# A change to a kernel

A Trainium2 kernel in Tile. Each change is traced through the code before it is run; then its result is given, and at the end why.

## The inputs

From the reference program:

~~~python
D_MODEL = 1024
BATCH = 1
SEQ = 1024
DEPTH = 1
ATTN_HEADS = 8
ATTN_KV_HEADS = 2
ATTN_HEAD_DIM = 64
ATTN_GROUP = ATTN_HEADS // ATTN_KV_HEADS
WINDOW = 128
ATTN_BLOCK = WINDOW
ATTN_Q_WIDTH = ATTN_HEADS * ATTN_HEAD_DIM
ATTN_KV_WIDTH = ATTN_KV_HEADS * ATTN_HEAD_DIM
MLSTM_HEADS = 4
MLSTM_QK_DIM = 64
MLSTM_V_DIM = 128
MLSTM_QK_WIDTH = MLSTM_HEADS * MLSTM_QK_DIM
MLSTM_V_WIDTH = MLSTM_HEADS * MLSTM_V_DIM
MLSTM_CHUNK = 128
CONV_WIDTH = 4
D_FF = -(-(8 * D_MODEL) // (3 * 256)) * 256
NORM_EPS = 1e-6
SPLIT_SIZES = (ATTN_Q_WIDTH, ATTN_KV_WIDTH, ATTN_KV_WIDTH,
               2 * MLSTM_QK_WIDTH, MLSTM_V_WIDTH,
               MLSTM_V_WIDTH, MLSTM_HEADS, MLSTM_HEADS,
               D_MODEL, D_MODEL)
IN_WIDTH = sum(SPLIT_SIZES)
kernel_name = "hybrid_swa_sink_alibi_mlstm_gated_swiglu"
_drawn_inputs = setup_inputs
def setup_inputs(seed: int = 0) -> dict:
    key = jax.random.key(seed)
    ks = jax.random.split(key, 20)
    f32 = jnp.float32
    def nrm(k, shape, scale):
        return jax.random.normal(k, shape, f32) * scale
    return {
        "x": nrm(ks[0], (BATCH, SEQ, D_MODEL), 1.0),
        "norm1_g": 1.0 + nrm(ks[1], (DEPTH, D_MODEL), 0.02),
        "w_in": nrm(ks[2], (DEPTH, D_MODEL, IN_WIDTH), D_MODEL ** -0.5),
        "conv_w": nrm(ks[3], (DEPTH, CONV_WIDTH, 2 * MLSTM_QK_WIDTH), CONV_WIDTH ** -0.5),
        "conv_b": nrm(ks[4], (DEPTH, 2 * MLSTM_QK_WIDTH), 0.01),
        "i_bias": nrm(ks[5], (DEPTH, MLSTM_HEADS), 0.1),
        "f_bias": jnp.linspace(3.0, 6.0, MLSTM_HEADS, dtype=f32)[None, :] + nrm(ks[6], (DEPTH, MLSTM_HEADS), 0.1),
        "mlstm_norm_g": 1.0 + nrm(ks[7], (DEPTH, MLSTM_V_WIDTH), 0.02),
        "attn_sinks": nrm(ks[8], (DEPTH, ATTN_HEADS), 0.5),
        "w_attn_branch": nrm(ks[9], (DEPTH, ATTN_Q_WIDTH, D_MODEL), ATTN_Q_WIDTH ** -0.5),
        "w_mlstm_branch": nrm(ks[10], (DEPTH, MLSTM_V_WIDTH, D_MODEL), MLSTM_V_WIDTH ** -0.5),
        "w_out": nrm(ks[11], (DEPTH, D_MODEL, D_MODEL), D_MODEL ** -0.5),
        "norm2_g": 1.0 + nrm(ks[12], (DEPTH, D_MODEL), 0.02),
        "w_ffn_gate": nrm(ks[13], (DEPTH, D_MODEL, D_FF), D_MODEL ** -0.5),
        "w_ffn_up": nrm(ks[14], (DEPTH, D_MODEL, D_FF), D_MODEL ** -0.5),
        "w_ffn_down": nrm(ks[15], (DEPTH, D_FF, D_MODEL), D_FF ** -0.5),
        "final_norm_g": 1.0 + nrm(ks[16], (D_MODEL,), 0.02),
    }
def setup_inputs(seed=0):
    import zlib
    import numpy as np
    out = dict(_drawn_inputs(seed))
    spreads = {}
    factors = {'norm1_g': 3.939,
     'conv_b': 30.729,
     'i_bias': 64.0,
     'mlstm_norm_g': 8.0,
     'attn_sinks': 32.361,
     'norm2_g': 4.062,
     'final_norm_g': 8.167}
    for name, (base, spread) in spreads.items():
        noise = np.random.default_rng([zlib.crc32(name.encode()), seed]).standard_normal(out[name].shape)
        drawn = base * np.exp(spread * noise) if base else spread * noise
        out[name] = __import__('jax').numpy.asarray(drawn.astype(out[name].dtype))
    for name, factor in factors.items():
        out[name] = (out[name] * factor).astype(out[name].dtype)
    return out
~~~

## The kernel

This version passes the check below. Parts that the changes do not touch are left out, as marked.

~~~python
from contextlib import ExitStack
import numpy as np
import concourse.bass as bass
import concourse.tile as tile
from concourse import mybir
from concourse._compat import with_exitstack
F32 = mybir.dt.float32
F32R = mybir.dt.float32r
AF = mybir.ActivationFunctionType
ALU = mybir.AluOpType
PSUM = bass.MemoryType.PSUM
P = 128
S = 1024
D = 1024
FF = 2816
KD = D // P
NF = FF // P
NT = S // P
HALF = 512
EPS = 1e-6
BIG = 3.0e38
BF16 = mybir.dt.bfloat16
C_G1, C_G2, C_G3, C_GM, C_CW, C_CB, C_SINK, C_IB, C_FB, C_SEL, C_HM, C_END = 0, 8, 16, 24, 28, 44, 48, 56, 57, 58, 66, 70
@with_exitstack
def hybrid_block(ctx, tc, xT, xt, par, g3row, cst, abias, w_fm, w_mv, w_br, w_pr, w_dn, out):
    nc = tc.nc
    V, A, G, T = nc.vector, nc.scalar, nc.gpsimd, nc.tensor
    NB, NX = 37, 1032
    cp = ctx.enter_context(tc.tile_pool(name="cp", bufs=1))
    sb = ctx.enter_context(tc.tile_pool(name="sb", bufs=1))
    wp = ctx.enter_context(tc.tile_pool(name="wp", bufs=1))
    wk = ctx.enter_context(tc.tile_pool(name="wk", bufs=3))
    sm = ctx.enter_context(tc.tile_pool(name="sm", bufs=2))
    dr = ctx.enter_context(tc.tile_pool(name="dr", bufs=1, space=bass.MemoryType.DRAM))
    pm = ctx.enter_context(tc.tile_pool(name="pm", bufs=3, space=PSUM))
    ph_a = ExitStack()
    pa = ph_a.enter_context(tc.tile_pool(name="pa", bufs=2, space=PSUM))
    ph_0 = ExitStack()
    p0 = ph_0.enter_context(tc.tile_pool(name="p0", bufs=6))
    def blk(name, dtype=F32, n=1024):
        return sb.tile([P, n], dtype, name=name, tag="blk", bufs=NB)
    def work(name, dtype=F32):
        return wk.tile([P, HALF], dtype, name=name, tag="wk", bufs=3)
    def mm_ps():
        return pm.tile([P, HALF], F32, name="mm", tag="mm", bufs=3)
    def sc_ps():
        return pa.tile([P, HALF], F32, name="sc", tag="sc", bufs=2)
    def tp_ps():
        return pa.tile([P, HALF], F32, name="tp", tag="tp", bufs=2)
    def po_ps():
        return pa.tile([P, HALF], F32, name="po", tag="po", bufs=1)
    lo_eng = [V]
    def split(hi, lo, src, eng=V):
        A.activation(hi, src, AF.Copy)
        eng.tensor_tensor(lo, src, hi.bitcast(F32), ALU.subtract)
    def weights(src, nk, w=P):
        return weights_split(weights_load(src, nk * w), nk, w)
    def weights_load(src, n):
        raw = wp.tile([P, n], F32, name="wraw", tag="wraw", bufs=2)
        nc.sync.dma_start(out=raw, in_=src)
        return raw
    def weights_split(raw, nk, w=P, parts_at=None):
# ... lines 63 to 65 left out
        def part(c):
            hi = wp.tile([P, per * w], F32R, name="whi", tag="whi", bufs=5)
            lo = wp.tile([P, per * w], F32R, name="wlo", tag="wlo", bufs=5)
            split(hi, lo, raw[:, c:c + per * w], lo_eng[0])
            parts.append((hi, lo))
        for c in range(0, n, per * w):
            part(c) if parts_at is None else parts_at.append(lambda c=c: part(c))
        def at(k):
            hi, lo = parts[k // per]
            o = (k % per) * w
            return hi[:, o:o + w], lo[:, o:o + w]
        return at
    def product(ps, terms, between=None):
        n = len(terms)
        for i, (ah, al, bh, bl) in enumerate(terms):
            T.matmul(ps, ah, bh, start=(i == 0), stop=False)
            T.matmul(ps, ah, bl, start=False, stop=False)
            T.matmul(ps, al, bh, start=False, stop=(i == n - 1))
            if i == 1 and between:
                between()
    def hs(h):
        return slice(h * HALF, (h + 1) * HALF)
    def proj(wt, act, nk, h, ps=None, between=None):
        ps = mm_ps() if ps is None else ps
        product(ps, [wt(k) + act(k, h) for k in range(nk)], between)
        return ps
    def pv2(b):
        return b.rearrange("p (h t) -> p h t", h=2)
    prm = cp.tile([P, C_END], F32, name="prm")
    nc.sync.dma_start(out=prm, in_=par)
    ones = cp.tile([P, P], F32, name="ones")
    V.memset(ones, 1.0)
    nhalf = cp.tile([P, 8], F32, name="nhalf")
    V.memset(nhalf, -0.5)
    idn = cp.tile([P, P], F32, name="idn")
    msk = cp.tile([P, P], F32, name="msk")
    selr = cp.tile([64, 8], F32R, name="selr")
    nsink = cp.tile([P, 8], F32, name="nsink")
    Rt = cp.tile([P, S], F32, name="Rt")
    rstd1 = cp.tile([P, NT], F32, name="rstd1")
    def rstd_of(dst, ss, n, nt):
        V.tensor_scalar(dst[:, :nt], ss, 1.0 / n, EPS, ALU.mult, ALU.add)
        G.tensor_tensor(dst[:, :nt], dst[:, :nt], nhalf[:, :nt], ALU.pow)
    def rows_of(dst, rs, c0, ps):
        for t in range(4):
            T.matmul(ps[:, t * P:(t + 1) * P], rs[:, c0 + t:c0 + t + 1].to_broadcast([P, P]), idn, start=True, stop=True)
        A.activation(dst, ps, AF.Copy)
    ones_r = cp.tile([P, P], F32R, name="ones_r")
    A.activation(ones_r, ones, AF.Copy)
    warm = po_ps()
    for _ in range(6):
        T.matmul(warm, ones_r, ones_r[:, 0:1].to_broadcast([P, HALF]), start=True, stop=True)
    u, wq = [], [None] * 4
    xrs = [p0.tile([P, S], F32, name="xr", tag="x", bufs=6) for k in range(4)]
    wr = [wp.tile([P, 1024], F32, name="wraw", tag="wraw", bufs=2) for i in range(2)]
    def load(dst, src, *halves):
        for h in halves or (None,):
            c = slice(0, 1024) if h is None else hs(h)
            nc.sync.dma_start(out=dst[:, c], in_=src[:, c])
# ... lines 125 to 136 left out
    for k in range(KD):
# ... lines 138 to 140 left out
        for h, c in enumerate((hs(0), hs(1)) if k < 2 else (slice(0, S),)):
            A.activation(h_[:, c], xr[:, c], AF.Copy, scale=g)
            V.scalar_tensor_tensor(l_[:, c], xr[:, c], g, h_[:, c].bitcast(F32), ALU.mult, ALU.subtract)
            if k == 0:
                todo[h][0]()
# ... lines 146 to 148 left out
        if k + 4 < KD:
            xr = p0.tile([P, S], F32, name="xr", tag="x", bufs=6)
# ... lines 151 to 156 left out
    ss1 = sm.tile([P, 8], F32, name="ss1", bufs=1)
    for t in range(NT):
        x_ = p0.tile([P, S], F32, name="xt", tag="x", bufs=6)
# ... lines 160 to 171 left out
    for i in range(4):
        wt = wq[i] or weights(w_fm[i], KD)
        for h in range(2):
            if i == 3 and h == 1:
                continue
            qps.append(proj(wt, u_, KD, h, banks[2 * i + h]()))
# ... lines 178 to 188 left out
    for h in range(2):
        ps = proj(wt, u_, KD, h)
        kf = work("kf")
        V.tensor_tensor(kf, ps, Rt[:, hs(h)], ALU.mult)
        for g in range(2):
            rows, rest = slice(g * 64, g * 64 + 64), slice(64 - g * 64, 128 - g * 64)
            kh, kl = khl[g][0][:, hs(h)], khl[g][1][:, hs(h)]
            A.activation(kh[rows], kf[rows], AF.Copy)
            A.activation(kh[rest], kf[rows], AF.Copy)
            V.tensor_tensor(kl[rows], kf[rows], kh[rows].bitcast(F32), ALU.subtract)
            V.tensor_copy(kl[rest], kl[rows].bitcast(F32))
    wt = weights(w_fm[5], KD)
    vT = blk("vT")
    vhl = []
    for h in range(2):
        ps = proj(wt, u_, KD, h)
        A.activation(vT[:, hs(h)], ps, AF.Copy)
    def v_tokens(h):
        pt = tp_ps()
# ... lines 208 to 211 left out
        for t in range(4):
            i = h * 4 + t
            A.activation(vf[:, t * P:(t + 1) * P], pt[:, t * P:(t + 1) * P], AF.Copy, scale=rstd1[:, i:i + 1])
        v_ = blk("vhl", F32R).rearrange("p (a b d) -> p a b d", a=8, b=2)
        vf = vf.rearrange("p (a d) -> p a d", a=8)
# ... lines 217 to 219 left out
    ab = sb.tile([P, 2048], BF16, name="ab", tag="blk", bufs=NB)
# ... lines 221 to 224 left out
    pA = ph_a1.enter_context(tc.tile_pool(name="pA", bufs=2))
    o = [[None, None], [None, None]]
    st_a = {}
    def attn_a(n, g):
# ... lines 229 to 232 left out
        sv = pA.tile([P, 4, 256], F32, name="s", bufs=2)
        mx = sm.tile([P, 4], F32, name="mx")
        qs = pA.tile([P, 4, P], F32R, name="qs", bufs=2)
        for p in range(2):
            src, d = pv2(qT[half][p])[rows, :, pos:pos + P], slice(2 * p, 2 * p + 2)
            A.activation(qs[rows, d], src, AF.Copy)
            G.tensor_tensor(qs[rest, d], src, qs[rows, d].bitcast(F32), ALU.subtract)
        for p in range(2):
            ps = sc_ps()
# ... lines 242 to 251 left out
        nm = sm.tile([P, 4], F32, name="nm")
        V.scalar_tensor_tensor(nm, mx, -1.0, nsink[:, sk], ALU.mult, ALU.min)
        es = sm.tile([P, 4], F32, name="es")
        V.tensor_tensor(es, nm, nsink[:, sk], ALU.subtract)
        den = sm.tile([P, 4], F32, name="den")
        for hh in range(4):
            A.activation(sv[:, hh, c0:256], sv[:, hh, c0:256], AF.Exp, bias=nm[:, hh:hh + 1], scale=1.0,
                         accum_out=den[:, hh:hh + 1])
        A.activation(es, es, AF.Exp)
# ... lines 261 to 265 left out
    def attn_b(n, g):
# ... lines 267 to 269 left out
        sv = st_a.pop((n, g))
        if g == 0 and n % 4 == 0:
            for p in range(2):
                o[half][p] = blk("o")
        pts = {}
        for kb in range(k0, 2):
# ... lines 276 to 278 left out
            hi = pA.tile([P, HALF], F32R, name="pth", bufs=3)
            lo = pA.tile([P, HALF], F32R, name="ptl", bufs=3)
# ... lines 281 to 283 left out
    def attn_c(n, g):
# ... lines 285 to 289 left out
        for kb in range(k0, 2):
            i = n - 1 + kb
            for e in range(2):
                T.matmul(po, vhl[i // 4][:, (i % 4) * 2 + g], pts[kb][e], start=(kb == k0 and e == 0), stop=(kb == 1 and e == 1))
        ot = pA.tile([64, HALF], F32, name="ot", bufs=1)
        A.activation(ot, po[64:128], AF.Copy)
        for p in range(2):
            V.tensor_tensor(pv2(o[half][p])[rows, :, pos:pos + P], pv2(po[0:64, p * 256:(p + 1) * 256]),
                            pv2(ot[:, p * 256:(p + 1) * 256]), ALU.add)
    qk = [[None, None], [None, None]]
    def conv_items():
        for i in range(4):
            wt = weights(w_fm[6 + i], KD)
            cr = blk("cr")
            for h in range(2):
# ... lines 305 to 312 left out
                for j in range(2, -1, -1):
                    lag = 3 - j
                    z0 = lag if h == 0 else 0
                    dst = acc if j else res
                    if j == 0 and z0:
                        V.tensor_copy(res[:, 0:z0], acc[:, 0:z0])
                    V.scalar_tensor_tensor(dst[:, z0:], cr[:, h * HALF + z0 - lag:(h + 1) * HALF - lag], cw(j),
                                           acc[:, z0:], ALU.mult, ALU.add)
                yield
    gt = cp.tile([P, 64], F32, name="gt")
    vbv = []
    def mv_items():
        for grp in range(2):
# ... lines 326 to 328 left out
            for t in range(NT):
                if grp == 0 and t % 2 == 0:
                    vbv.append(blk("vb", F32, NX).rearrange("p (c h v) -> p c h v", c=2, h=4))
                ps = mm_ps()
# ... lines 333 to 338 left out
                vd = vbv[t // 2][:, t % 2, grp * 2:grp * 2 + 2]
                A.activation(vd[:, :, 0:128], pv2(ps[:, 0:256]), AF.Copy, scale=rstd1[:, t:t + 1])
                V.tensor_scalar(vd[:, :, 128], ps[:, 0:2], 1.0, 1.0, ALU.max, ALU.min)
                V.tensor_scalar(gt[:, grp * 32 + t * 4:grp * 32 + t * 4 + 4], ps[:, 256:260], rstd1[:, t:t + 1], None, ALU.mult)
                yield
    def silu_qk():
        for i in range(4):
            for h in range(2):
                r = pv2(qk[i // 2][h])[:, i % 2]
                A.activation(r, r, AF.Silu, bias=prm[:, C_CB + i:C_CB + i + 1])
    def run(it, n=1):
        for _ in range(n):
            next(it, None)
    def gate(dst, wt, h, sigmoid=True):
        ps = proj(wt, u_, KD, h)
        V.tensor_tensor(dst, ps, Rt[:, hs(h)], ALU.mult)
        if sigmoid:
            A.activation(dst, dst, AF.Sigmoid)
    gad = dr.tile([KD, P, S], F32, name="gad")
    gmd = dr.tile([KD, P, S], F32, name="gmd")
    od = dr.tile([2, 2, P, S], F32, name="od")
    def ga_items():
        for j in range(KD):
            wt = weights(w_fm[10 + j], KD)
            ga = blk("ga")
            for h in range(2):
                gate(ga[:, hs(h)], wt, h, False)
                if h:
                    nc.sync.dma_start(out=gad[j], in_=ga)
                yield
# ... lines 369 to 385 left out
    nmub = cp.tile([64, HALF], F32R, name="nmub")
    nmu = cp.tile([32, P], F32, name="nmu")
    gtok = cp.tile([P, 160], F32, name="gtok")
    def gates():
# ... lines 390 to 398 left out
        A.activation(na, na, AF.Ln, bias=1.0)
        V.scalar_tensor_tensor(lf, f_, 0.0, na, ALU.min, ALU.subtract)
        yield
        gw = pA.tile([P, NX], F32, name="gw", tag="Y", bufs=2)[:, 0:1024].rearrange("p (a t) -> p a t", a=8)
        z, wi, enm, wst, mu, b_, cz = (gw[r32, a, :] for a in range(7))
        V.tensor_tensor_scan(b_, ones[r32, :], lf, 0.0, ALU.mult, ALU.add)
        V.tensor_tensor(z, ip, b_, ALU.subtract)
        V.tensor_tensor_scan(cz, z, z, -BIG, ALU.max, ALU.max)
        yield
# ... lines 408 to 410 left out
        row = sm.tile([1, 64], F32, name="row", bufs=1)
        V.tensor_copy(row, pc[0:1, 0:64])
        mpr = sm.tile([1, 36], F32, name="mpr", bufs=1)
# ... lines 414 to 421 left out
        mp = sm.tile([32, 1], F32, name="mp", bufs=1)
        V.tensor_copy(mp, pc2[r32, 0:1])
        V.tensor_scalar(mu, cz, mp, None, ALU.max)
        V.tensor_scalar(nmu, mu, -1.0, None, ALU.mult)
        A.activation(wi, mu, AF.Exp, bias=mp, scale=-1.0)
        V.tensor_tensor(na, b_, mu, ALU.add)
        A.activation(enm, na, AF.Exp, scale=-1.0)
        A.activation(wst, z, AF.Exp, bias=nmu[:, P - 1:P], scale=1.0)
        V.tensor_scalar(wst, wst, 0.125, None, ALU.mult)
        spread = work("spread")[r32].rearrange("p (h t) -> p h t", h=4)
        V.tensor_tensor(spread, nmu.unsqueeze(1).to_broadcast([32, 4, P]),
                        prm[r32, C_HM:C_HM + 4].unsqueeze(2).to_broadcast([32, 4, P]), ALU.mult)
        nv = nmub.rearrange("p (h t) -> p h t", h=4)
        A.activation(nv[0:32], spread, AF.Copy)
        V.tensor_tensor(nv[32:64], spread, nv[0:32].bitcast(F32), ALU.subtract)
        dg = sm.tile([32, 32], F32, name="dg", bufs=1)
        V.tensor_scalar(dg, idn[r32, r32], wi[:, P - 1:P], None, ALU.mult)
# ... lines 439 to 442 left out
        T.matmul(pt[:, 128:160], ones[r32, :], dg, start=True, stop=True)
        V.tensor_copy(gtok, pt[:, 0:160])
        yield
    tz, twi, tenm, tws, tdec = (gtok[:, a * 32:(a + 1) * 32] for a in range(5))
    hT = [None] * 4
    st_m, C = {}, [None]
    def hd(c, w, h):
        return pv2(qk[w][c // 4])[(h % 2) * 64:(h % 2) * 64 + 64, h // 2, (c % 4) * P:(c % 4 + 1) * P]
    def col(c, t_, h):
        return t_[:, c * 4 + h:c * 4 + h + 1]
    def slot(h):
        i = (h % 2) * 2 + h // 2
        return slice(i * P, (i + 1) * P)
    def ml_a(c):
        pw = mm_ps()
        T.matmul(pw, selr[:, c:c + 1].to_broadcast([64, P]), nmub, start=True, stop=True)
        x_ = pA.tile([P, NX], F32, name="wsw", tag="X", bufs=2)
# ... lines 460 to 462 left out
        for h in range(4):
            A.activation(w_[:, slot(h)], w_[:, slot(h)], AF.Exp, bias=col(c, tz, h), scale=1.0)
        for e in range(2):
            psc = sc_ps()
# ... lines 467 to 472 left out
        if c < NT - 1:
# ... lines 474 to 476 left out
            kw = pA.tile([P, 256], F32, name="kw", bufs=2)
# ... lines 478 to 480 left out
    def ml_b(c):
        sw, kw = st_m.pop(c)
        vc = vbv[c // 2][:, c % 2]
        y_ = pA.tile([P, NX], F32, name="num", tag="Y", bufs=2)
# ... lines 485 to 487 left out
        if c > 0:
            for e in range(2):
# ... lines 490 to 493 left out
                for i in range(2):
                    A.activation(num[:, 2 * i + e], pqv[:, i], AF.Copy, scale=col(c, twi, 2 * i + e))
        if c < NT - 1:
            Cn = pA.tile([P, 2, 129], F32, name="C", bufs=2)
# ... lines 498 to 518 left out
        den = sm.tile([P, 4], F32, name="mden")
# ... lines 520 to 522 left out
        ssq = sm.tile([P, 4], F32, name="mss")
        for h in range(4):
            A.activation(hn[:, h * P:(h + 1) * P], num[:, h, 0:128], AF.Square, scale=den[:, h:h + 1],
                         accum_out=ssq[:, h:h + 1])
        rstd_of(ssq, ssq, 128, 4)
# ... lines 528 to 531 left out
    def ml_c(c):
        hn = st_m.pop((c, 1))
        if c % 2 == 0:
            hT[c // 2] = blk("hT")
        ph = po_ps()
        for h in range(4):
            T.transpose(ph[:, h * P:(h + 1) * P], hn[:, h * P:(h + 1) * P], idn)
        A.activation(hT[c // 2].rearrange("p (h t) -> p h t", h=4)[:, :, (c % 2) * P:(c % 2 + 1) * P],
                     ph.rearrange("p (h t) -> p h t", h=4), AF.Copy)
    gates_ = gates()
    run(gates_)
# ... lines 543 to 548 left out
    pA = ph_a.enter_context(tc.tile_pool(name="pA2", bufs=2))
# ... lines 550 to 552 left out
    PG, PO, PF, PN = 0, 6, 10, 10 + 2 * NP2
    ORDER = (1, 6, 5, 7, 2, 3, 4)
    LA = 4
    def halves(t):
        return t if isinstance(t, list) else (t[:, 0:HALF], t[:, HALF:1024])
    def first_two(n0, *steps):
        return [(n, i) for i2 in steps for n in (n0, n0 + 1) for i in i2]
    SEQ = first_two(PG, (1,), (2,), (5,), (6, 7), (3, 4)) + [(n, i) for n in range(PG + 2, PO) for i in ORDER]
    NSG = len(SEQ)
# ... lines 562 to 565 left out
    def z_of(n):
        return fz["u" if n < PO else "m" if n < PF else "f"]
    def operand_sum(i, kt, R):
        (z11, z12), (z21, z22) = halves(R[2 * kt]), halves(R[2 * kt + 1])
        if i <= 3:
            return {1: z11, 2: z21, 3: z22}[i]
        dst, a, b, op = {5: (z11, z11, z12, ALU.subtract), 6: (z11, z22, z11, ALU.add),
                         7: (z12, z12, z22, ALU.subtract), 4: (z21, z21, z11, ALU.subtract)}[i]
        (V if kt % 2 else G).tensor_tensor(dst, a, b, op)
        return dst
    def operand_split(w, i, kt, src):
        z = blk("z" + w, F32R)
        split(z[:, 0:HALF], z[:, HALF:1024], src)
        fz[w][i, kt] = halves(z)
    def operand(w, i, kt, R):
        operand_split(w, i, kt, operand_sum(i, kt, R))
# ... lines 582 to 584 left out
    U_ = {}
    def u_load(kt, late=False):
        for k in (2 * kt, 2 * kt + 1):
            scale = prm[:, C_G1 + k:C_G1 + k + 1]
            if late:
                U_[k] = [work("xz"), work("xz") if k == 2 * kt else half("xz", "hs", 3)]
                for h in range(2):
                    nc.sync.dma_start(out=U_[k][h], in_=xT[k, :, hs(h)])
                    A.activation(U_[k][h], U_[k][h], AF.Copy, scale=scale)
            else:
                U_[k] = blk("xz")
                nc.sync.dma_start(out=U_[k], in_=xT[k])
                G.tensor_scalar(U_[k], U_[k], scale, 1.0, ALU.mult, ALU.mult)
    ml_a(0)
    run(gai)
    pieces, at_ = [], {}
    def u_piece(kt, done_, next_):
        if done_:
            operand_split("u", done_, kt, at_[done_, kt])
        if next_:
            at_[next_, kt] = operand_sum(next_, kt, U_)
# ... lines 606 to 623 left out
    pb = ctx.enter_context(tc.tile_pool(name="pb", bufs=1, space=PSUM))
    pC = ctx.enter_context(tc.tile_pool(name="pC", bufs=1))
    def half(name, tag, bufs):
        return pC.tile([P, HALF], F32, name=name, tag=tag, bufs=bufs)
    def ev_(name):
        return half(name, "ev", 7)
    n_mm = [0]
    def mm_ps():
        n_mm[0] += 1
        return bank(n_mm[0] % 2, 0)
    def st_ps():
        return pb.tile([P, HALF], F32, name="st", tag="st", bufs=2)
    def bank(s, i):
        if i == 3:
            return st_ps()
        if s == 0:
            return pm.tile([P, HALF], F32, name="mm", tag="mm", bufs=3)
        return pb.tile([P, HALF], F32, name="mb", tag="mb", bufs=3)
    raws, hl, sums = {}, {}, {}
    def load_pair(n):
        if n in raws or n >= PN:
            return
        r = [wp.tile([P, 1024], F32, name="wraw", tag="wraw", bufs=2)]
        odd = n < PO and n % 2
        r.append([half("wr2", "hs", 3), half("wr2", "hs", 3)] if odd else blk("wr2"))
        for i in range(2):
            if odd and i:
                for k in range(2):
                    nc.sync.dma_start(out=r[i][k], in_=w_pr[n, i, :, hs(k)])
# ... lines 653 to 655 left out
    def prep(g):
        n, i = SEQ[g]
        if (n, i) in ((PO, 4), (PO + 1, 4)):
            load_pair(n + 2)
        elif i == 6 and n + 1 not in (PG + 1, PF + 1) and not PO <= n + 1 <= PF:
            load_pair(n + 1)
        x11, x12, x21, x22 = raws[n]
        def s_(k, a, b):
            sums[n, k] = half("s_", "ws", 4)
            G.tensor_tensor(sums[n, k], a, b, ALU.add)
        if i in (5, 6) and (n, 5) not in sums:
            s_(5, x21, x22)
        if i == 6:
            s_(6, sums[n, 5], x11)
        elif i == 7:
            s_(7, x11, x21)
        elif i == 3:
            s_(3, x12, sums[n, 6])
        src = {1: x11, 2: x12, 4: x22}
        hi = wp.tile([P, HALF], F32R, name="whi", tag="whi", bufs=5)
        lo = wp.tile([P, HALF], F32R, name="wlo", tag="wlo", bufs=5)
        split(hi, lo, src[i] if i in src else sums[n, i])
        hl[n, i] = (hi, lo)
    def three(ps, xh, xl, zh, zl, start, stop, more):
        T.matmul(ps, xh, zh, start=start, stop=False, skip_group_check=more)
        T.matmul(ps, xh, zl, start=False, stop=False, skip_group_check=more)
        T.matmul(ps, xl, zh, start=False, stop=stop, skip_group_check=more)
    def seven(ps, n, i, more=False):
        hi, lo = hl.pop((n, i))
        z = z_of(n)
        for kt in range(4):
            c = slice(kt * P, (kt + 1) * P)
            zh, zl = z[i, kt]
            three(ps, hi[:, c], lo[:, c], zh, zl, kt == 0 and not more, kt == 3, more)
    bks, evs = {}, {}
    def product7(n, i, dst, out):
        s = n % 2
        b, e = bks.setdefault(n, {}), evs.setdefault(n, {})
        k = {1: 0, 2: 0, 6: 1, 7: 2, 4: 2, 5: 3, 3: 3}[i]
        more = i in (2, 3, 4)
        if not more:
            b[k] = bank(s, k)
        seven(b[k], n, i, more)
        if i == 1:
            e["v"] = ev_("v")
            A.activation(e["v"], b[0], AF.Copy)
        elif i == 6:
            V.tensor_tensor(e["v"], b[1], e["v"], ALU.subtract)
        elif i == 5:
            e["d5"] = ev_("d5")
            A.activation(e["d5"], b[3], AF.Copy)
        elif i == 7:
            e["w"] = ev_("w")
            V.tensor_tensor(e["w"], b[2], e["v"], ALU.add)
            G.tensor_tensor(e["w"], e["w"], e["d5"], ALU.subtract)
            out(n, 3, e["w"])
        elif i == 2:
            out(n, 0, b[0])
        else:
            ij = 1 if i == 3 else 2
            c = dst(n, ij)
            V.tensor_tensor(c, b[k], e["v"], ALU.subtract if i == 3 else ALU.add)
            out(n, ij, c)
    late = []
    def out_gate(n, ij, c):
        j, h = 2 * n + ij // 2, ij % 2
        dst = c if ij else ev_("c")
        (V if ij in (0, 1) else G).tensor_tensor(dst, c, Rt[:, hs(h)], ALU.mult)
        late.append(lambda: sig_gate(dst, j, h))
    def sig_gate(dst, j, h):
        A.activation(dst, dst, AF.Sigmoid)
        if j >= 4:
            late.append(lambda: nc.sync.dma_start(out=gmd[j - 4, :, hs(h)], in_=dst))
            return
        for q in range(2):
            t = hT[h * 2 + q][:, j * 256:(j + 1) * 256]
            V.scalar_tensor_tensor(t, t, prm[:, C_GM + j:C_GM + j + 1], dst[:, q * 256:(q + 1) * 256], ALU.mult, ALU.mult)
    load_pair(PG)
    u_load(2, True)
    load_pair(PG + 1)
    prep(0)
    prep(1)
    todo_u = [lambda i=i, kt=kt: operand("u", i, kt, U_) for kt in (2, 3) for i in (5, 6, 7, 4)]
    for t in todo_u[:4]:
        t()
    prep(2)
    prep(3)
    u_load(3, True)
    todo_u = todo_u[4:]
    os_, hs_, mg, gmv, wt_y = {}, {}, {}, {}, {}
    def load_o(h, p):
        os_[h, p] = blk("o")
        nc.sync.dma_start(out=os_[h, p], in_=od[h, p])
    def split_o(h, p):
        hi, lo = blk("oh", F32R), blk("ol", F32R)
        split(hi, lo, os_[h, p])
        os_[h, p] = (pv2(hi), pv2(lo))
    def load_g(j):
        for d, src, nm in ((mg, gad, "mg"), (gmv, gmd, "gv")):
            d[j] = blk(nm)
            nc.sync.dma_start(out=d[j], in_=src[j])
    for g in range(NSG):
        n, i = SEQ[g]
        if g + LA < NSG:
            prep(g + LA)
        if g in (0, 1, 3, 8):
            todo_u.pop(0)()
        now = late[:]
        product7(n, i, lambda n, ij: ev_("c"), out_gate)
        for f_ in now:
            late.remove(f_)
            f_()
        if n == PO - 1:
            if i == 1:
                for h in range(2):
                    for p in range(2):
                        load_o(h, p)
                load_g(0)
            elif i in (5, 7, 2, 3):
                k = (5, 7, 2, 3).index(i)
                split_o(k // 2, k % 2)
                if i == 2:
                    wt_y[0] = weights(w_br[0], 4)
    while late:
        late.pop(0)()
    for h in range(2):
        for p in range(2):
            hi, lo = (pv2(blk("hh", F32R)), pv2(blk("hl", F32R)))
            hs_[h, p] = hi, lo
            for q in range(2):
                c = slice(q * 256, (q + 1) * 256)
                split(hi[:, :, c], lo[:, :, c], pv2(hT[h * 2 + q][:, p * HALF:(p + 1) * HALF]))
    o_ = lambda k, h: tuple(b[:, k % 2] for b in os_[h, k // 2])
    h_ = lambda k, h: tuple(b[:, k % 2] for b in hs_[h, k // 2])
    for j in range(KD):
        if j + 1 < KD:
            load_g(j + 1)
        wt = wt_y.get(j) or weights(w_br[j], 4)
        wy = weights(w_br[8 + j], 4)
        if j == KD - 1:
            load_pair(PO)
            load_pair(PO + 1)
            prep(NSG)
            prep(NSG + 1)
        A.activation(mg[j], mg[j], AF.Sigmoid)
        if j % 2:
            for i in (1, 5):
                operand("m", i, j // 2, mg)
        for h in range(2):
            ps = proj(wt, o_, 4, h)
            V.tensor_tensor(mg[j][:, hs(h)], ps, mg[j][:, hs(h)], ALU.mult)
        for h in range(2):
            ps = proj(wy, h_, 4, h)
            V.tensor_tensor(gmv[j][:, hs(h)], ps, gmv[j][:, hs(h)], ALU.mult)
            G.tensor_tensor(mg[j][:, hs(h)], gmv[j][:, hs(h)], mg[j][:, hs(h)], ALU.add)
    x2d = dr.tile([NT, P, D], F32, name="x2d")
    hd_ = dr.tile([7, NP2, P, HALF], F32, name="hd_")
    ss2 = cp.tile([P, NT, KD], F32, name="ss2")
    rstd2 = cp.tile([P, 8], F32, name="rstd2")
    F_, xres, later = {}, {}, []
    def to_tokens(xc, j, h):
        pt = bank(j // 2 % 2, 0)
        for t in range(4):
            T.transpose(pt[:, t * P:(t + 1) * P], xc[:, t * P:(t + 1) * P], idn)
        x_, junk = work("x2"), gtok[:, 0:P]
        for q in range(2):
            c = slice(q * 256, (q + 1) * 256)
            if q == 0:
                A.activation(x_[:, c], pt[:, c], AF.Copy)
            else:
                V.tensor_copy(x_[:, c], pt[:, c])
        for t in range(4):
            c = slice(t * P, (t + 1) * P)
            A.activation(junk, x_[:, c], AF.Square, accum_out=ss2[:, h * 4 + t, j:j + 1])
        nc.sync.dma_start(out=x2d[h * 4:(h + 1) * 4, :, j * P:(j + 1) * P].rearrange("t p c -> p t c"),
                          in_=x_.rearrange("p (t c) -> p t c", t=4))
    def load_res(n, ij):
        j, h = 2 * (n - PO) + ij // 2, ij % 2
        xres[n, ij] = half("xr", "hs", 3)
        nc.sync.dma_start(out=xres[n, ij], in_=xT[j, :, hs(h)])
    def out_x(n, ij, c):
        j, h = 2 * (n - PO) + ij // 2, ij % 2
        xc = c if ij else ev_("xc")
        (V if ij == 0 else G).tensor_tensor(xc, c, xres.pop((n, ij)), ALU.add)
        if j not in F_:
            F_[j] = blk("f")
        A.activation(F_[j][:, hs(h)], xc, AF.Copy, scale=prm[:, C_G2 + j:C_G2 + j + 1])
        later.append((xc, j, h))
        if len(later) > 2:
            to_tokens(*later.pop(0))
    sgs = {}
    def h_store(p, i, src):
        if i:
            nc.sync.dma_start(out=hd_[i - 1, p], in_=src)
    def h_sums(p, h):
        x11, x21, x12, x22 = (h[k] for k in range(4))
        def s_(i, a, b, op, eng):
            t = half("hs", "hs", 3)
            eng.tensor_tensor(t, a, b, op)
            h_store(p, i, t)
            return t
        s_(7, x11, x21, ALU.subtract, G)
        s1 = s_(5, x21, x22, ALU.subtract, G)
        s2 = s_(6, s1, x11, ALU.subtract, G)
        s_(3, x12, s2, ALU.add, V)
    def dst_h(n, ij):
        return sgs[n][ij] if n % 2 == 0 else ev_("c")
    def out_h(n, ij, c):
        dst = sgs[n][ij]
        if n % 2 == 0:
            (G if ij == 3 else V).tensor_tensor(dst, c, Rt[:, hs(ij % 2)], ALU.mult)
            A.activation(dst, dst, AF.Silu)
        else:
            (V if ij in (0, 2) else G).tensor_tensor(dst, c, dst, ALU.mult)
            h_store((n - PF) // 2, {0: 1, 1: None, 2: 2, 3: 4}[ij], dst)
            if ij == 2:
                h_sums((n - PF) // 2, sgs[n])
    DORD = (1, 5, 2, 3, 6, 7, 4)
    NC_ = 7 * NP2
    LD, LP = 6, 4
    draw, dop, sT, dtm = {}, {}, {}, {}
    def t_at(p):
        if (p // 2) not in sT:
            sT[p // 2] = blk("sT")
        return halves(sT[p // 2])[p % 2]
    def dload(c):
        i, p = DORD[c // NP2], c % NP2
        t = blk("ld")
        draw[c] = t
        nc.sync.dma_start(out=t[:, 0:HALF], in_=hd_[i - 1, p])
        def ld(k, j, dst=None):
            dst = ev_("lz") if dst is None else dst
            nc.sync.dma_start(out=dst, in_=w_dn[2 * p + k, :, hs(j)])
            return dst
        z = t[:, HALF:1024]
        if i in (1, 2, 3):
            ld(*{1: (0, 0), 2: (1, 0), 3: (1, 1)}[i], z)
        elif i == 5:
            dtm[c] = ld(0, 0), ld(0, 1)
        elif i == 7:
            dtm[c] = ld(1, 1), ld(0, 1)
        elif i == 6:
            dtm[c] = (ld(1, 1),)
        else:
            dtm[c] = (ld(1, 0),)
    def dprep(c):
        i, p = DORD[c // NP2], c % NP2
        t = draw.pop(c)
        z, tm = t[:, HALF:1024], dtm.pop(c, None)
        if i == 5:
            G.tensor_tensor(t_at(p), *tm, ALU.add)
            A.activation(z, t_at(p), AF.Copy)
        elif i == 6:
            G.tensor_tensor(t_at(p), tm[0], t_at(p), ALU.add)
            A.activation(z, t_at(p), AF.Copy)
        elif i == 7:
            G.tensor_tensor(z, *tm, ALU.add)
        elif i == 4:
            G.tensor_tensor(z, tm[0], t_at(p), ALU.add)
        hi, lo = blk("xzh", F32R), blk("xzl", F32R)
        split(hi, lo, t)
        dop[c] = hi, lo
    todo = [("m", i, kt, mg) for i in (6, 7, 2, 3, 4) for kt in range(4)]
    early_f = {(PO + 2, 5): [(1, 0)], (PO + 3, 1): [(1, 1)], (PO + 3, 5): [(5, 0)], (PO + 2, 6): [(5, 1)],
               (PO + 2, 7): [(6, 0)], (PO + 3, 6): [(6, 1)], (PO + 3, 7): [(7, 0), (7, 1)], (PO + 2, 2): [(1, 2)],
               (PO + 2, 3): [(5, 2)], (PO + 2, 4): [(6, 2)], (PO + 3, 2): [(1, 3)],
               (PO + 3, 3): [(5, 3)], (PO + 3, 4): [(6, 3)]}
    need = [(n + k, ij) for n in (PO, PO + 2) for k, ijs in ((0, (3,)), (1, (3,)), (0, (0, 1, 2)), (1, (0, 1, 2))) for ij in ijs]
    for _ in range(3):
        load_res(*need.pop(0))
    prep(NSG + 2)
    prep(NSG + 3)
    for g in range(NSG, len(SEQ)):
        n, i = SEQ[g]
        if g + LA < len(SEQ):
            prep(g + LA)
        if n < PF:
            if (n, i) in ((PF - 1, 7), (PF - 1, 2)):
                load_pair(PF + (i == 2))
            product7(n, i, lambda n, ij: ev_("c"), out_x)
            if i in (7, 2, 3, 4) and need:
                load_res(*need.pop(0))
            for i_, kt in early_f.get((n, i), ()):
                operand("f", i_, kt, F_)
            if (n, i) == (PF - 1, 4):
                todo = [("f", 7, kt, F_) for kt in (2, 3)] + [("f", i_, kt, F_) for i_ in (2, 3, 4) for kt in range(4)]
        else:
            if i == 1 and n % 2 == 0:
                sgs[n] = sgs[n + 1] = [x for _ in range(2) for x in halves(blk("sg"))]
            if (n, i) == (PF, 7):
                held = []
                product7(n, i, dst_h, lambda *a: held.append(a))
            elif (n, i) == (PF + 1, 6):
                product7(n, i, dst_h, out_h)
                for h in range(2):
                    rows_of(Rt[:, hs(h)], rstd2, h * 4, pm.tile([P, HALF], F32, name="mm", tag="mm", bufs=3))
                out_h(*held[0])
            else:
                product7(n, i, dst_h, out_h)
            if later:
                to_tokens(*later.pop(0))
                if not later:
                    V.tensor_reduce(rstd2, ss2, mybir.AxisListType.X, ALU.add)
                    rstd_of(rstd2, rstd2, D, NT)
        if n == PN - 1 and i in (7, 2, 3):
            for c in {7: range(LP), 2: range(2), 3: range(2, LP)}[i]:
                (dload if i == 7 else dprep)(c)
        for _ in range(2):
            if todo:
                operand(*todo.pop(0))
    def dmm(ps, c, t, start, stop, more):
        (xh, zh), (xl, zl) = (halves(x) for x in dop[c])
        ts = slice(t * P, (t + 1) * P)
        three(ps, xh[:, ts], xl[:, ts], zh, zl, start, stop, more)
    def quarters(name):
        return [x for _ in range(2) for x in halves(blk(name))]
    for c in range(LP, LD):
        dload(c)
    g3 = blk("g3")
    nc.sync.dma_start(out=g3, in_=g3row)
    b1, b2 = None, None
    e, xo, ss3 = {}, {}, {}
    def load_x2(t):
        xo[t] = blk("xo")
        nc.sync.dma_start(out=xo[t], in_=x2d[t])
    def add_r(t, d, src):
        V.scalar_tensor_tensor(xo[t][:, hs(d)], src, rstd2[:, t:t + 1], xo[t][:, hs(d)], ALU.mult, ALU.add)
    def add_scaled(t, d, c):
        A.activation(c, c, AF.Copy, scale=rstd2[:, t:t + 1])
        G.tensor_tensor(xo[t][:, hs(d)], c, xo[t][:, hs(d)], ALU.add)
    def square(t, d):
        if t not in ss3:
            ss3[t] = sm.tile([P, 4], F32, name="ss3", bufs=4)
        A.activation(work("junk"), xo[t][:, hs(d)], AF.Square, scale=D ** -0.5, accum_out=ss3[t][:, d:d + 1])
    def finish(t):
        ss = ss3[t]
        rs = ss[:, 3:4]
        V.tensor_scalar(rs, ss[:, 0:1], ss[:, 1:2], EPS, ALU.add, ALU.add)
        G.tensor_tensor(rs, rs, nhalf[:, 0:1], ALU.pow)
        for d in range(2):
            x_ = xo[t][:, hs(d)]
            V.scalar_tensor_tensor(x_, x_, rs, g3[:, hs(d)], ALU.mult, ALU.mult)
            nc.sync.dma_start(out=out[0, t * P:(t + 1) * P, hs(d)], in_=x_)
    def evacuated(i, t, ps):
        if t == 0 and i in (1, 5, 3):
            e[i] = quarters("e")
        if i in (1, 5, 3):
            A.activation(e[i][t], ps, AF.Copy)
        elif i == 2:
            add_r(t, 0, ps)
            square(t, 0)
        elif i == 6:
            v, c12 = e[1][t], e[3][t]
            V.tensor_tensor(v, ps, v, ALU.add)
            V.tensor_tensor(c12, c12, v, ALU.subtract)
            add_scaled(t, 1, c12)
            square(t, 1)
            if t > 0:
                finish(t - 1)
        elif i == 7:
            w, c22 = e[1][t], e[5][t]
            V.tensor_tensor(w, ps, w, ALU.add)
            V.tensor_tensor(c22, c22, w, ALU.subtract)
            add_r(t + 4, 0, w)
            add_scaled(t + 4, 1, c22)
            square(t + 4, 1)
        else:
            add_r(t + 4, 0, ps)
            square(t + 4, 0)
            finish(t + 4)
    for q, i in enumerate(DORD):
        more = i in (2, 3)
        if i in (1, 6, 4):
            b1 = [bank(0, t) for t in range(4)]
        elif i in (5, 7):
            b2 = [bank(1, t) for t in range(4)]
        bs = b1 if i in (1, 2, 6, 4) else b2
        if i in (2, 7):
            if i == 7:
                finish(3)
            for t in range(4):
                load_x2(t if i == 2 else t + 4)
        tail = LP if i == 4 else 0
        for p in range(NP2):
            c = q * NP2 + p
            if c + LD < NC_:
                dload(c + LD)
            if c + LP < NC_:
                dprep(c + LP)
            if p < NP2 - tail:
                for t in range(4):
                    dmm(bs[t], c, t, p == 0 and not more, p == NP2 - 1, more)
        for t in range(4):
            for p in range(NP2 - tail, NP2):
                dmm(bs[t], q * NP2 + p, t, False, p == NP2 - 1, more)
            evacuated(i, t, bs[t])
def _layout(i):
    f = np.float32
    a = {k: np.asarray(v) for k, v in i.items()}
    x = a["x"][0]
    xT = np.ascontiguousarray(x.T).reshape(KD, P, S)
    par = np.zeros((P, C_END), f)
    par[:, C_G1:C_G1 + 8] = a["norm1_g"][0].reshape(8, P).T
    par[:, C_G2:C_G2 + 8] = a["norm2_g"][0].reshape(8, P).T
    par[:, C_G3:C_G3 + 8] = a["final_norm_g"].reshape(8, P).T
    par[:, C_GM:C_GM + 4] = a["mlstm_norm_g"][0].reshape(4, P).T
    par[:, C_CW:C_CW + 16] = a["conv_w"][0].reshape(4, 4, P).transpose(2, 1, 0).reshape(P, 16)
    par[:, C_CB:C_CB + 4] = a["conv_b"][0].reshape(4, P).T
    par[:, C_SINK:C_SINK + 8] = a["attn_sinks"][0][None, :]
    par[0:32, C_IB] = np.tile(a["i_bias"][0], 8)
    par[0:32, C_FB] = np.tile(a["f_bias"][0], 8)
    r = np.arange(64) % 32
    par[0:64, C_SEL:C_SEL + 8] = r[:, None] // 4 == np.arange(8)[None, :]
    par[0:64, C_HM:C_HM + 4] = r[:, None] % 4 == np.array([0, 2, 1, 3])[None, :]
    causal = np.arange(P)[:, None] <= np.arange(P)[None, :]
    cst = np.concatenate([np.eye(P, dtype=f), np.where(causal, 0.0, -1.0e30).astype(f)], axis=1)
    dist = (np.arange(P)[:, None] - np.arange(2 * P)[None, :] + P)
    valid = (dist >= 0) & (dist < P)
    slopes = np.exp2(-8.0 * np.arange(1, 9, dtype=f) / 8).astype(f)
    ab = np.stack([np.where(valid, -(sl * dist.astype(f)), -BIG).astype(f) for sl in slopes])
    import ml_dtypes
    abias = np.ascontiguousarray(ab.transpose(1, 0, 2)).reshape(P, 2048).astype(ml_dtypes.bfloat16)
    def cols(w):
        K, N = w.shape
        return np.ascontiguousarray(w.reshape(K // P, P, N // P, P).transpose(2, 1, 0, 3)).reshape(N // P, P, K)
    w = a["w_in"][0]
    aq = w[:, 0:512].reshape(D, 2, 4, 64).transpose(0, 2, 1, 3).reshape(D, 512)
    w_fm = cols(np.concatenate([aq, w[:, 512:1280], w[:, 2312:3336]], axis=1))
    mv = w[:, 1280:1792]
    g0 = np.concatenate([mv[:, 0:256], w[:, 2304:2308]], axis=1)
    g1 = np.concatenate([mv[:, 256:512], w[:, 2308:2312]], axis=1)
    w_mv = np.stack([g.reshape(2, 4, P, 260).transpose(0, 2, 1, 3).reshape(2, P, 1040) for g in (g0, g1)])
    wa = a["w_attn_branch"][0].reshape(2, 4, 64, D).transpose(1, 0, 2, 3).reshape(512, D)
    w_br = np.concatenate([cols(wa), cols(a["w_mlstm_branch"][0])], axis=0)
    pairs = lambda t: cols(t).reshape(t.shape[1] // 256, 2, P, 4, 2, P).transpose(0, 1, 2, 4, 3, 5).reshape(-1, 2, P, D)
    gu = np.stack([pairs(a[k][0]) for k in ("w_ffn_gate", "w_ffn_up")], axis=1).reshape(-1, 2, P, D)
    w_pr = np.concatenate([pairs(np.concatenate([w[:, 1792:2304], w[:, 3336:4360]], axis=1)), pairs(a["w_out"][0]), gu])
    w_dn = a["w_ffn_down"][0].reshape(NF, P, D)
    return [xT, x.reshape(NT, P, D), par, np.tile(a["final_norm_g"][None, :], (P, 1)), cst, abias, w_fm, w_mv, w_br, w_pr, w_dn]
_NAMES = ["xT", "xt", "par", "g3row", "cst", "abias", "w_fm", "w_mv", "w_br", "w_pr", "w_dn"]
def kernel(**inputs):
    import concourse.bacc as _bacc
    from concourse.bass_utils import run_bass_kernel_spmd as _run
    nc = _bacc.Bacc("TRN2", target_bir_lowering=False, num_devices=1, dynamic_dma_scratch_size=1024)
    arrays, args = {}, []
    for name, arr in zip(_NAMES, _layout(inputs)):
        arr = np.ascontiguousarray(arr)
        arrays[f"in_{name}_dram"] = arr
        args.append(nc.dram_tensor(f"in_{name}_dram", arr.shape, mybir.dt.from_np(arr.dtype), kind="ExternalInput").ap())
    args.append(nc.dram_tensor("out_0_dram", (1, S, D), F32, kind="ExternalOutput").ap())
    with tile.TileContext(nc) as tc:
        hybrid_block(tc, *args)
    r = _run(nc, [arrays], core_ids=[0])
    return r.results[0]["out_0_dram"]
~~~

## The check

Each version is built for the chip and then run in the instruction-level simulator with its race detector on. The run must end, and the outputs must be finite and agree with the reference within bounds. A version can fail by a data race, a semaphore race, a deadlock, NaN or inf, wrong values, a read of memory that it has not written, or a refusal by the build. The simulator fills memory that was never written with NaN and refuses most reads of bytes that still belong to an earlier tile. Tile gives a tile its slot at its first write; tiles of one tag take their slots in the order in which the code first writes them, while other ready work may be reordered; a deadlock over slots is found when the kernel is built.

## Change 1, to the kernel above

~~~diff
--- before.py
+++ after.py
@@ -870,7 +870,7 @@
             h_store((n - PF) // 2, {0: 1, 1: None, 2: 2, 3: 4}[ij], dst)
             if ij == 2:
                 h_sums((n - PF) // 2, sgs[n])
-    DORD = (1, 5, 2, 3, 6, 7, 4)
+    DORD = (1, 5, 3, 6, 7, 4, 2)
     NC_ = 7 * NP2
     LD, LP = 6, 4
     draw, dop, sT, dtm = {}, {}, {}, {}
@@ -895,8 +895,6 @@
         elif i == 7:
             dtm[c] = ld(1, 1), ld(0, 1)
         elif i == 6:
-            dtm[c] = (ld(1, 1),)
-        else:
             dtm[c] = (ld(1, 0),)
     def dprep(c):
         i, p = DORD[c // NP2], c % NP2
@@ -904,14 +902,12 @@
         z, tm = t[:, HALF:1024], dtm.pop(c, None)
         if i == 5:
             G.tensor_tensor(t_at(p), *tm, ALU.add)
-            A.activation(z, t_at(p), AF.Copy)
-        elif i == 6:
-            G.tensor_tensor(t_at(p), tm[0], t_at(p), ALU.add)
-            A.activation(z, t_at(p), AF.Copy)
         elif i == 7:
             G.tensor_tensor(z, *tm, ALU.add)
-        elif i == 4:
-            G.tensor_tensor(z, tm[0], t_at(p), ALU.add)
+        if i in (5, 6, 4):
+            A.activation(z, t_at(p), AF.Copy)
+        if i in (3, 6):
+            G.tensor_tensor(t_at(p), z if i == 3 else tm[0], t_at(p), ALU.add)
         hi, lo = blk("xzh", F32R), blk("xzl", F32R)
         split(hi, lo, t)
         dop[c] = hi, lo
@@ -980,12 +976,9 @@
         nc.sync.dma_start(out=xo[t], in_=x2d[t])
     def add_r(t, d, src):
         V.scalar_tensor_tensor(xo[t][:, hs(d)], src, rstd2[:, t:t + 1], xo[t][:, hs(d)], ALU.mult, ALU.add)
-    def add_scaled(t, d, c):
-        A.activation(c, c, AF.Copy, scale=rstd2[:, t:t + 1])
-        G.tensor_tensor(xo[t][:, hs(d)], c, xo[t][:, hs(d)], ALU.add)
     def square(t, d):
         if t not in ss3:
-            ss3[t] = sm.tile([P, 4], F32, name="ss3", bufs=4)
+            ss3[t] = gtok[:, P + 4 * t:P + 4 * t + 4]
         A.activation(work("junk"), xo[t][:, hs(d)], AF.Square, scale=D ** -0.5, accum_out=ss3[t][:, d:d + 1])
     def finish(t):
         ss = ss3[t]
@@ -997,45 +990,41 @@
             V.scalar_tensor_tensor(x_, x_, rs, g3[:, hs(d)], ALU.mult, ALU.mult)
             nc.sync.dma_start(out=out[0, t * P:(t + 1) * P, hs(d)], in_=x_)
     def evacuated(i, t, ps):
-        if t == 0 and i in (1, 5, 3):
+        if t == 0 and i in (1, 5, 3, 6):
             e[i] = quarters("e")
         if i in (1, 5, 3):
             A.activation(e[i][t], ps, AF.Copy)
-        elif i == 2:
+            if i == 3:
+                add_r(t, 0, e[1][t])
+        elif i == 6:
+            v, c12 = e[6][t], e[3][t]
+            V.tensor_tensor(v, ps, e[1][t], ALU.add)
+            V.tensor_tensor(c12, c12, v, ALU.subtract)
+            add_r(t, 1, c12)
+            square(t, 1)
+        elif i == 7:
+            w, c22 = e[6][t], e[5][t]
+            V.tensor_tensor(w, ps, w, ALU.add)
+            V.tensor_tensor(c22, c22, w, ALU.subtract)
+            add_r(t + 4, 1, c22)
+            add_r(t + 4, 0, w)
+            square(t + 4, 1)
+        else:
+            t = t + 4 if i == 4 else t
             add_r(t, 0, ps)
             square(t, 0)
-        elif i == 6:
-            v, c12 = e[1][t], e[3][t]
-            V.tensor_tensor(v, ps, v, ALU.add)
-            V.tensor_tensor(c12, c12, v, ALU.subtract)
-            add_scaled(t, 1, c12)
-            square(t, 1)
-            if t > 0:
-                finish(t - 1)
-        elif i == 7:
-            w, c22 = e[1][t], e[5][t]
-            V.tensor_tensor(w, ps, w, ALU.add)
-            V.tensor_tensor(c22, c22, w, ALU.subtract)
-            add_r(t + 4, 0, w)
-            add_scaled(t + 4, 1, c22)
-            square(t + 4, 1)
-        else:
-            add_r(t + 4, 0, ps)
-            square(t + 4, 0)
-            finish(t + 4)
+            finish(t)
     for q, i in enumerate(DORD):
-        more = i in (2, 3)
+        more = i == 3
         if i in (1, 6, 4):
             b1 = [bank(0, t) for t in range(4)]
-        elif i in (5, 7):
+        elif i != 3:
             b2 = [bank(1, t) for t in range(4)]
-        bs = b1 if i in (1, 2, 6, 4) else b2
-        if i in (2, 7):
-            if i == 7:
-                finish(3)
+        bs = b1 if i in (1, 6, 4) else b2
+        if i in (3, 7):
             for t in range(4):
-                load_x2(t if i == 2 else t + 4)
-        tail = LP if i == 4 else 0
+                load_x2(t if i == 3 else t + 4)
+        tail = LP if i == 2 else 0
         for p in range(NP2):
             c = q * NP2 + p
             if c + LD < NC_:
~~~

### Trace

**1. Diff walk.**
- `DORD` becomes `(1, 5, 3, 6, 7, 4, 2)`: order of the seven down-projection products.
- `dload`: product 6 loads `ld(1, 0)` (was `ld(1, 1)`). Product 4 loads no extra operand. Touches tag `ev` and dict `dtm`.
- `dprep`: `t_at(p)` (tiles `sT`) is now updated at 3 and 6, and copied to `z` at 5, 6, 4.
- `add_scaled` goes; its uses become `add_r`.
- `ss3[t]` becomes a slice of `gtok` instead of an `sm` tile.
- - `evacuated`: new `e[6]` (tag `blk`), C11 in two parts, `finish` now only at products 4 and 2.
- Main loop: `more` only at 3, bank choice, `load_x2` at 3 and 7, tail at 2.

**2. Is the operand for each product still right?** Take one pair `p`, with z11 = w(0,0), z12 = w(0,1), z21 = w(1,0), z22 = w(1,1).
- c = p (i=1): z = z11, by DMA.
- c = 11+p (i=5): `G.tensor_tensor(t_at(p), *tm, ALU.add)` gives T = z11+z12; z = T.
- c = 22+p (i=3): `ld(*{...3: (1, 1)}[i], z)` gives z = z22; then T becomes z11+z12+z22, with `tm` None and unused.
- c = 33+p (i=6): `A.activation(z, t_at(p), AF.Copy)` takes T before G adds `tm[0]` = z21. So z = z11+z12+z22, and T then includes z21.
- c = 44+p (i=7): z = z22+z12.
- c = 55+p (i=4): `dtm.pop(c, None)` is None and unused; z = T, all four blocks.
- c = 66+p (i=2): z = z21.

The old operands for 6 and 4 were `ld(1,1)`+T and `ld(1,0)`+T, which are the same sums. The copy and the later G write touch one Tile tile, so the ordering semaphore for that write after read is generated. `split(hi, lo, t)` runs after z is filled in every branch.

**3. Does the algebra still close?** The left sums from `h_sums` are x7 = x11−x21, x5 = x21−x22, x6 = x5−x11, x3 = x12+x6.
- v = M6+M1 = (x21−x22)(z11+z12+z22) − x11(z12+z22).
- e[3] = M5+M3, since 3 accumulates on 5's banks. e[3]−v = x11z12+x12z22 = C12.
- w = M7+v = x21z11 − x22(z11+z12+z22).
- e[5]−w = x21z12+x22z22 = C22.
- w+M4 = x21z11+x22z21 = C21.
- M1+M2 = C11, now added in two steps.

In code, `add_r(t, 0, e[1][t])` at i=3 and `add_r(t, 0, ps)` at i=2 make C11. At 7, `add_r(t + 4, 0, w)`, then at 4 `add_r` on t+4, make C21. C12 goes to `(t, 1)` and C22 to `(t+4, 1)`. All four blocks get each term once, on top of the residual. `add_r` also does scale plus add in one V instruction, which is `add_scaled`'s arithmetic.

**4. Is a value in `e` overwritten early?** Previously v was built in `e[1]`. Now `V.tensor_tensor(v, ps, e[1][t], ALU.add)` writes `e[6][t]`, so `e[1]` stays M1 for its read at 3, traced earlier anyway. `e[6]` is created at t=0 of i=6, and each quarter t is written before 7 reads it. `e[5]` is copied after product 5's stop and before 3 adds into the same banks: evacuation 5 is traced before product 3's matmuls, and Tile keeps them apart by bank.

**5. PSUM.** `bank(0, t)` is three `mm` plus one `st`; `bank(1, t)` is three `mb` plus one `st`; totals 3+3+2 = 8 banks.
- 1: b1. 5: b2. 3: b2 retained, since `elif i != 3` skips it. 6: b1 anew. 7: b2. 4: b1. 2: b2.

The `st` slots alternate: 1 and 5 take the two; 6 needs the one that 1's copy released, 7 the one released after 3's copy, 4 after 6, 2 after 7. Each release depends only on an earlier evacuation, so no cycle arises.

Start flags are `p == 0 and not more`. For 2, more is False, so p=0 starts a new group; the Trainium skill (PSUM page) requires the first matmul of a group to clear the written-bits. For 3 start is False on every p, and it adds onto bits set by 5 in its own banks. No other group shares those banks.

**6. Tail loop.** At i=2, tail=4: p = 0..6 run over all t, then each t does p = 7..10 and stops at p=10. The c values are 66..76; `dprep(c + LP)` covers up to 76 at p=6 (c=72). `dop[73..76]` exist before the tail. The `dload(c + LD)` calls stop at c=70, and 76 is the last valid index.

**7. Slots of tag `blk` (37).** Could the longer lifetimes deadlock? At 6's evacuation: `g3` 1, `sT` 6, `e` 8, `xo` 4, `dop` for five indices at most 10, `ld` at most 3: 32. At 7: `e[5]`, `e[6]` 4, `xo` 8, `sT` 6, `g3` 1, plus 13: 32. During 3: `e` 6, `xo` 4, `sT` 6, `g3` 1, plus 13: 30. At 2, `e` and `sT` are dead. Each stays under 37, and each release waits only on instructions traced earlier. The down phase's opening, where FFN tiles are still dying, is unchanged up to the third product.

Tag `ev` (7): products 5 and 7 take two each, with three loads alive at most between `dload` and `dprep`: 6.

**8. `gtok` as statistics.** `ss3[t] = gtok[:, P + 4*t:P + 4*t + 4]`; t=0 gives 128..131, t=7 gives 156..159, inside the width 160. `gtok` sits in `cp`, open for the whole kernel. Among the other users: `tdec` is columns 128..159, read only by mLSTM steps traced long before; `junk` is columns 0..127 in `to_tokens`, disjoint and traced earlier. Does the accumulator output add to old bytes? `ss3` was previously a fresh tile with no memset, as `ss2` is, so the output must replace. Columns 0 and 1 are written by `square`, column 3 by `finish`; column 2 is never read.

**9. Who has written before `finish(t)`?** For t=4..7: `square(·,1)` at 7, `square(·,0)` at 4, then `finish`. For t=0..3: `square(t,1)` at 6, `square(t,0)` at 2, then `finish`. Each half is squared after its last `add_r`: half 0 of t=0..3 gets M1 at 3, M2 at 2, then the square. Every t is finished exactly once, and the reassigned `t` within `evacuated` is local. The dropped `finish(3)` and `finish(t - 1)` have these replacements.

**10. `xo`.** `load_x2(t)` at i=3 runs before evacuation 3 uses `xo[0..3]`; at i=7 before `xo[4..7]`. The `x2d` stores were traced in the FFN phase. No other caller of `add_scaled` remains in the printed lines.

**11. Left-out lines.** `load_pair`, `product7` and the mLSTM parts are partly omitted; none of them touches the changed names in the down phase, beyond `tdec`, whose readers come earlier in trace order.

**12. Weighing.** No fault was found. The riskiest new access is the running T in `sT`, read for 6 and then extended; it is closed by the copy preceding `if i in (3, 6)` and by 3 preceding 6 in `DORD`. The reuse of `gtok` is second and fits exactly. The forecast is that the version passes.

Verdict before the run: it passes the check (chance of passing: 93 in 100).

### Result

The version passed the check.

## Why change 1 passed

A near version deadlocked:

~~~text
DeadlockException: Deadlock detected!
Tile ss3_11016 (needed by I-11018, InstActivation from kernel.py::982) is waiting for a slot of tag 'ss3' (without tag= or offset=, a tile's tag is its name) of pool 'sm' (bufs=4); all of that tag's slots are held by ss3_10750, ss3_10756, ss3_10762, ss3_10768.
If the tiles on a line above must be live at the same time, raise bufs= for their tag or give some of them another tag.
  line 1095, in kernel: with tile.TileContext(nc) as tc:
~~~

From that version to this one:

~~~diff
--- before.py
+++ after.py
@@ -979,5 +979,5 @@
     def square(t, d):
         if t not in ss3:
-            ss3[t] = sm.tile([P, 4], F32, name="ss3", bufs=4)
+            ss3[t] = gtok[:, P + 4 * t:P + 4 * t + 4]
         A.activation(work("junk"), xo[t][:, hs(d)], AF.Square, scale=D ** -0.5, accum_out=ss3[t][:, d:d + 1])
     def finish(t):
~~~

The new order most easily breaks on the lifetime of the row statistics. `square(t, 1)` for t = 0..3 runs at product 6, but `finish(t)` for those rows now stands at product 2, last in `DORD`. Product 7 comes between and runs `square(t + 4, 1)`. So eight sets are live together. `ss3[t] = gtok[:, P + 4 * t:P + 4 * t + 4]` gives each t its own columns, 128..131 up to 156..159 of 160, and needs no slot.

The near version kept `sm.tile([P, 4], F32, name="ss3", bufs=4)`. Its message says four tiles hold every `ss3` slot while `ss3_11016`, needed by the activation I-11018, waits. By the printed order the four are t = 0..3 and the waiting one is t = 4.

The message does not say why product 2 could not run ahead to free a slot. Likely the `junk` tiles: `square(0, 0)` needs a `work("junk")` first written after that of `square(4, 1)`, and one tag is first written in code order.

The former order called `finish(t - 1)` inside product 6 and `finish(3)` before product 7, so four slots sufficed. The deciding rule, slots held until the last use, shows in the message and the code.

On a chip. No chip run of this version is shown, and a pass in the simulator leaves that open.

The trace in hindsight. The forecast was right. Steps 8 and 9 bear on the deciding line. Step 8 proves that the columns fit and argues that no earlier user clashes, though the lines that read `tdec` are left out; step 9 gives the order of `square` and `finish`. Neither joins them into the count of eight live sets, and step 7 counts slots only for `blk` and `ev`, so the real risk was closed without being named.

Step 10 is false: "The `x2d` stores were traced in the FFN phase". `out_x` calls `to_tokens` once `later` exceeds two, so 14 of the 16 stores are traced in the output projection and two in the FFN phase. All still precede `load_x2`.

Step 11 rests on left-out lines, and it is false in one point: it calls `product7` partly omitted, but `product7` is printed in full. The result settles the doubt on `blk` slots at the build, and the doubt on `gtok` reuse for the simulator only.

To carry over. When products are reordered and a row's finishing step moves behind another product's first write to the same tag, count how many of that tag's tiles are live at once against `bufs`, including small statistics tiles.
